# A change to a kernel

A Trainium2 kernel in raw Bass. Each change is traced through the code before it is run; then its result is given, and at the end why.

## The inputs

From the reference program:

~~~python
D_MODEL = 1024
BATCH = 1
SEQ = 512
DEPTH = 2
N_MIXERS = 2
HEAD_DIM = 64
V_DIM = 2 * HEAD_DIM
N_HEADS = D_MODEL // V_DIM
QK_WIDTH = N_HEADS * 2 * HEAD_DIM
V_WIDTH = N_HEADS * V_DIM
ROT_DIM = HEAD_DIM // 4
ROPE_THETA = 500000.0
Q_BLOCK = 128
CONV_WIDTH = 3
CONV_DIM = D_MODEL
D_FF = 4 * D_MODEL
EPS = 1e-6
N_ATTN = (DEPTH + 1) // 2
N_CONV = DEPTH // 2
N_A_LAYERS = DEPTH // 2
N_B_LAYERS = DEPTH - N_A_LAYERS
DN_ALPHA = (2 * DEPTH) ** 0.25
DN_BETA = (8 * DEPTH) ** -0.25
SSD_EXPAND = 2
SSD_D_INNER = SSD_EXPAND * D_MODEL
SSD_HEAD_DIM = 64
SSD_N_HEADS = SSD_D_INNER // SSD_HEAD_DIM
SSD_N_GROUPS = 8
SSD_HEADS_PER_GROUP = SSD_N_HEADS // SSD_N_GROUPS
SSD_D_STATE = 128
SSD_CONV = 4
SSD_CHUNK = 128
SSD_GN = SSD_N_GROUPS * SSD_D_STATE
SSD_CONV_DIM = SSD_D_INNER + 2 * SSD_GN
SSD_IN_DIM = 2 * SSD_D_INNER + 2 * SSD_GN + SSD_N_HEADS
SSD_DT_MIN = 0.001
SSD_DT_MAX = 0.1
MLA_N_HEADS = D_MODEL // 128
MLA_Q_RANK = 384
MLA_KV_RANK = 256
MLA_NOPE = 128
def setup_inputs(seed=0):
    out = dict(first_inputs(seed))
    for name, value in second_inputs(seed + 1).items():
        if name != "x":
            out[name + "_2"] = value
    return out
def setup_inputs(seed=0):
    import zlib
    import numpy as np
    out = dict(_drawn_inputs(seed))
    spreads = {}
    factors = {'attn_lambda_q2': 8.0,
     'norm_mlp_post': 3.092,
     'ssd_conv_b_2': 8.0,
     'ssd_D_2': 8.0,
     'ssd_norm_g_2': 8.0,
     'kv_norm_g_2': 8.0,
     'kv_up_k_2': 3.083,
     'q_down_proj_2': 2.676,
     'q_norm_g_2': 8.0,
     'q_up_proj_2': 2.731,
     'ffn_conv_b_2': 6.678}
    for name, (base, spread) in spreads.items():
        noise = np.random.default_rng([zlib.crc32(name.encode()), seed]).standard_normal(out[name].shape)
        drawn = base * np.exp(spread * noise) if base else spread * noise
        out[name] = __import__('jax').numpy.asarray(drawn.astype(out[name].dtype))
    for name, factor in factors.items():
        out[name] = (out[name] * factor).astype(out[name].dtype)
    return out
~~~

## The kernel

This version passes the check below. Parts that the changes do not touch are left out, as marked.

~~~python
import math
from contextlib import ExitStack, contextmanager
import numpy as np
import concourse.bass as bass
from concourse import mybir
F32 = mybir.dt.float32
F32R = mybir.dt.float32r
I32 = mybir.dt.int32
ACT = mybir.ActivationFunctionType
ALU = mybir.AluOpType
AX_X = mybir.AxisListType.X
P = 128
T = 512
TB = T // P
D = 1024
DT_ = D // P
# ... lines 17 to 23 left out
HALF_ROT = 8
# ... lines 25 to 37 left out
FFN_HALVES = (10, 12)
# ... lines 39 to 47 left out
    at, n = {}, 0
# ... lines 49 to 52 left out
        at[name] = n
# ... lines 54 to 56 left out
    at, n = {}, 0
    for name, k in (("ident", P), ("ones", P), ("rot2", P), ("causal", P), ("mask", P),
                    ("cos", T), ("sin", T)):
        at[name] = n
# ... lines 61 to 65 left out
        self.first = None
# ... lines 67 to 73 left out
        self.slot, self.k, self.width, self.source, self.use, self.freed = slot, k, width, source, use, freed
# ... lines 75 to 77 left out
def program(nc, a, out, sections=SECTIONS):
    ctx = ExitStack()
    V, NV = vector_columns()
    C, NC = constant_columns()
# ... lines 82 to 84 left out
    acc = sb("acc", [P, DT_, T])
# ... lines 86 to 105 left out
    ln = sb("ln", [P, 16])
    ps = ctx.enter_context(nc.psum_tensor("ps", [P, 8, T], F32))
    ident, ones = con[:, C["ident"]:C["ident"] + P], con[:, C["ones"]:C["ones"] + P]
    rot2 = con[:, C["rot2"]:C["rot2"] + P]
    ident_r, mask_r = cr[:, 0:P], cr[:, P:2 * P]
    causal = con[:, C["causal"]:C["causal"] + P].rearrange("p (a t) -> p a t", a=1).to_broadcast([P, 2, P])
    running = nc.dram_tensor("running", (SSD_H, RUN_W), F32, kind="Internal").ap()
    stat4, rstd4, half4 = sm[:, 0:4], sm[:, 4:8], sm[:, 8:12]
    lam = sm[:, 12:13]
    mx, nm, den, inv = sm[:, 16:24], sm[:, 24:32], sm[:, 32:40], sm[:, 40:48]
    oss, ovar, orstd = sm[:, 48:52], sm[:, 52:56], sm[:, 56:60]
    subg = sm[:, 60:61]
# ... lines 118 to 124 stand in the diff
        landed = [new(f"landed{k}") for k in range(RING)]
        hi_done = new("hi_done")
        lo_done = new("lo_done")
        multiplied = new("multiplied")
        gathered = new("gathered")
        sq_sum = new("sq_sum")
        shifted = new("shifted")
        ln_small = new("ln_small")
# ... lines 133 to 137 left out
        cross_stat = new("cross_stat")
        cross_var = new("cross_var")
        cross_rstd = new("cross_rstd")
        cross_bc = new("cross_bc")
# ... lines 142 to 154 left out
        normed = new("normed")
# ... lines 156 to 367 left out
        st.first = len(slabs)
# ... lines 369 to 379 left out
    def load_slabs(sp, first, end, behind=None):
        for n, slab in enumerate(slabs[first:end], first):
# ... lines 382 to 385 left out
            to = stg[:, slab.slot, 0:slab.k * slab.width].rearrange("p (k c) -> p k c", k=slab.k)
            width = slab.width // len(slab.source)
            for m, source in enumerate(slab.source):
                sp.dma_start(to[:, :, m * width:(m + 1) * width], source).then_inc(s.landed[slab.slot], 16)
            if behind:
                behind(sp, n)
    class Split:
# ... lines 393 to 401 left out
        def lo(self, pool, end):
            while self.lo_next < min(end, len(slabs)):
                slab = slabs[self.lo_next]
                pool.wait_ge(s.hi_done, self.lo_next + 1)
                w = slice(0, slab.k * slab.width)
                pool.tensor_tensor(wl[:, slab.slot, w], stg[:, slab.slot, w], wh[:, slab.slot, w].bitcast(F32),
                                   ALU.subtract).then_inc(s.lo_done, 1)
                self.lo_next += 1
    split = Split()
# ... lines 411 to 424 left out
    def multiply(pe, st, pos, i, po, xh, xl, x0, col0=0, m=P, first=True, last=True, signal=True, ready=None,
# ... lines 426 to 429 left out
        for j in range(j0, k):
# ... lines 431 to 433 left out
            end = product(pe, po, wh[:, slot, c:c + m], wl[:, slot, c:c + m], xh[:, x0 + j, :], xl[:, x0 + j, :],
                          first and j == 0, last and j == k - 1)
        if signal:
            end.then_inc(s.multiplied, 1)
    def multiply_together(pe, st, parts, i, h):
        for pos, _ in parts:
            pe.wait_ge(s.lo_done, st.at(pos, i) + 1)
        for j in range(DT_):
            h.ready(pe, j)
            for pos, po in parts:
                slot, width = slabs[st.at(pos, i)].slot, slabs[st.at(pos, i)].width
                w = slice(j * width, j * width + po.shape[0])
# ... lines 446 to 452 left out
    def tally(name, n):
        tallies[name] = tallies.get(name, 0) + n
        return tallies[name] - n
    class Dense:
        def __init__(self, st, xh, xl, parts, ready, kind, gather=None, from_parts=False, tail=0):
            self.gather, self.from_parts, self.tail = gather, from_parts, tail
            self.shift = gather == "sums"
            self.st, self.xh, self.xl, self.parts, self.ready, self.kind = st, xh, xl, parts, ready, kind
            self.tiles = len(st.slabs) // parts
            self.ring = 4 if tail else min(self.tiles, 4)
            self.bank = 4 if parts > 1 or (self.tiles > 4 and not tail) else 0
            self.full = DT_ - tail
            self.before = acc_before[0]
# ... lines 466 to 472 stand in the diff
        def order(self):
            return [(n, n // self.tiles, n % self.tiles) for n in range(self.full)]
        early, rows, ahead = 0, {}, False
        def part(self, pe, n, end):
            self.rows = dict(self.rows)
# ... lines 478 to 481 left out
            for j in range(j0, end):
                w = slice(j * P, (j + 1) * P)
# ... lines 484 to 486 left out
        def begin(self, count, banks, ahead=False):
# ... lines 488 to 496 left out
        def together(self, pe):
            for n in range(self.early):
                pe.wait_ge(s.lo_done, self.st.at(n, 0) + 1)
            for j in range(DT_):
                self.ready(pe, j)
                for n in range(self.early):
                    slab = slabs[self.st.at(n, 0)]
                    w = slice(j * P, (j + 1) * P)
# ... lines 505 to 532 left out
        def scalar(self, act):
# ... lines 534 to 536 left out
            for n, i, t in self.order():
                hi_after(act, st, (t + 1) * self.parts - 1, i)
                if self.gather == "squares":
                    act.wait_ge(s.acc_done, n + (SEED + self.before + 1))
                    act.wait_ge(s.sq_sum, n + (SEED + self.g0))
                    act.activation(tmp[:, 4 + n % 2, :], tile(acc, n), ACT.Square).then_inc(s.acc_sq, 1)
        def shift_sum(self, pe):
# ... lines 544 to 547 left out
            end.then_inc(s.cross_stat, 1)
        def shift_spread(self, pe):
            pe.wait_ge(s.cross_var, self.v0["cross_var"] + 1)
# ... lines 551 to 553 left out
            end.then_inc(s.cross_bc, 1)
        def shift_mean(self, dve):
            dve.wait_ge(s.cross_stat, self.v0["cross_stat"] + 1)
            dve.tensor_scalar(half_mean, ps[:, self.sum_bank, 0:4], 1.0 / (2 * P), None, ALU.mult)\
                .then_inc(s.cross_var, 1)
            dve.wait_ge(s.cross_bc, self.v0["cross_bc"] + 1)
        def shifts(self):
            return (2, 3, 4, 5, 0, 1, 6, 7) if self.ahead else (2, 0, 1, 3, 4, 5, 6, 7)
        def shift_tile(self, dve, n):
# ... lines 563 to 567 left out
            end.then_inc(s.shifted, 1)
        def wait_shift(self, eng, n):
            eng.wait_ge(s.shifted, self.sh0 + self.shifts().index(n) + 1)
# ... lines 571 to 574 left out
        def shifted_square(self, act, n):
# ... lines 576 to 582 left out
            act.wait_ge(s.sq_sum, SEED + self.g0 + k)
            act.activation(self.square_place(k), acc[:, n, :], ACT.Square).then_inc(s.acc_sq, 1)
        def shifted_sum(self, dve, n):
            k = self.square_order().index(n)
            dve.wait_ge(s.acc_sq, self.sq0 + k + 1)
            dve.wait_ge(s.sq_sum, SEED + self.g0 + k + 1)
            dve.tensor_tensor(gather2, gather2, self.square_place(k), ALU.add).then_inc(s.sq_sum, 1)
        def shifted_out(self, dve, n):
            wait_product(dve, self.st, (n % self.tiles + 1) * self.parts - 1, n // self.tiles)
# ... lines 592 to 594 left out
        def shifted_vector(self, dve):
            dve.memset(gather2, LN_EPS * D / P).then_inc(s.sq_sum, 1)
# ... lines 597 to 635 left out
        def shifted_gpsimd(self, pool):
# ... lines 637 to 648 left out
            pool.wait_ge(s.cross_stat, self.v0["cross_stat"] + 1)
# ... lines 650 to 657 left out
        def evict(self, dve, n, po, cols=slice(0, T)):
# ... lines 659 to 666 left out
        def vector(self, dve):
# ... lines 668 to 670 left out
            if self.gather:
                dve.memset(gather, 0.0).then_inc(s.sq_sum, 1)
            for j, i, t in self.order():
                wait_product(dve, st, (t + 1) * self.parts - 1, i)
# ... lines 675 to 683 left out
                if self.gather:
                    dve.wait_ge(s.acc_sq, j + (self.sq0 + 1))
                    src = tmp[:, 4 + j % 2, :]
                    dve.wait_ge(s.sq_sum, j + (SEED + self.g0 + 1))
                    dve.tensor_tensor(gather, gather, src, ALU.add).then_inc(s.sq_sum, 1)
# ... lines 689 to 696 left out
    class Up:
# ... lines 698 to 713 left out
        ahead, more = 4, 2
        first = 4
# ... lines 716 to 729 left out
        def vector(self, dve):
            for i in loop(dve, self.st.iters):
                for t in range(4):
# ... lines 733 to 736 left out
                    dve.tensor_tensor(tile(bl, 4 * i + t), tmp[:, 2 + t % 2, :],
                                      tile(bh, 4 * i + t).bitcast(F32), ALU.subtract).then_inc(s.hid_lo, 1)
# ... lines 739 to 749 left out
    def half_columns(half):
        return slice(half * T // 2, (half + 1) * T // 2)
    class Reduction:
# ... lines 753 to 755 left out
        def __init__(self, n, width, eps, bank, bank_in=7, squares=None):
# ... lines 757 to 765 left out
        def square(self, act, j, src, to):
            act.wait_ge(s.stat_used, SEED + self.s0 + j - 1)
            act.activation(tmp[:, to, :], src, ACT.Square).then_inc(s.stat_in, 1)
        def stat(self, pe, j):
            pe.wait_ge(s.stat_in, self.q0 + j + 1)
            src = tmp[:, 4 + j % 2, :]
# ... lines 772 to 779 left out
        def gpsimd(self, pool):
            pool.wait_ge(s.var_done, self.r + 1)
            pool.tensor_tensor(rstd4, stat4, half4, ALU.pow).then_inc(s.rstd_done, 1)
        def ready(self, eng):
            eng.wait_ge(s.bc_done, self.r + 1)
    class Deferred:
# ... lines 786 to 791 left out
        def square(self, act, j):
            if j > 1:
                act.wait_ge(s.pre_sum, self.a0 + j - 1)
            act.activation(tmp[:, 4 + j % 2, :], xT[:, j, :], ACT.Square).then_inc(s.pre_sq, 1)
        def add_up(self, pool, j):
# ... lines 797 to 799 left out
            else:
                pool.wait_ge(s.pre_sum, self.a0 + j)
                pool.tensor_tensor(gather, gather, tmp[:, 4 + j % 2, :], ALU.add).then_inc(s.pre_sum, 1)
        def stat(self, pe):
            pe.wait_ge(s.pre_sum, self.a0 + DT_)
# ... lines 805 to 808 left out
        def vector(self, dve):
            dve.wait_ge(s.pre_stat, self.s0 + 1)
            dve.tensor_scalar(r_two, ps[:, 7, 0:4], 1.0 / D, EPS, ALU.mult, ALU.add).then_inc(s.factor_done, 1)
# ... lines 812 to 830 left out
    class PreNorm:
# ... lines 832 to 839 left out
        def scalar(self, act):
# ... lines 841 to 847 left out
            for j in range(DT_):
                act.wait_ge(s.sq_sum, SEED + self.g0 + j)
                act.activation(tmp[:, 4 + j % 2, :], xT[:, j, :], ACT.Square).then_inc(s.acc_sq, 1)
            split.hi(act, 4)
        def vector(self, dve):
            dve.memset(gather, EPS * D / P).then_inc(s.sq_sum, 1)
            dve.wait_ge(s.vec_in, 16)
            for j in range(DT_):
                dve.wait_ge(s.h_hi, self.h + j + 1)
                dve.scalar_tensor_tensor(hl[:, j, :], xT[:, j, :], self.g(j), hh[:, j, :].bitcast(F32), ALU.mult,
                                         ALU.subtract).then_inc(s.h_lo, 1)
            for j in range(DT_):
                dve.wait_ge(s.acc_sq, self.sq0 + j + 1)
                dve.wait_ge(s.sq_sum, SEED + self.g0 + j + 1)
                dve.tensor_tensor(gather, gather, tmp[:, 4 + j % 2, :], ALU.add).then_inc(s.sq_sum, 1)
        def stat(self, pe):
            pe.wait_ge(s.const_r, 2)
            pe.wait_ge(s.sq_sum, SEED + self.g0 + DT_ + 1)
# ... lines 866 to 868 left out
            end.then_inc(s.cross_stat, 1)
        def variance(self, dve):
            dve.wait_ge(s.cross_stat, self.v0["cross_stat"] + 1)
            dve.tensor_scalar(stat4, ps[:, self.BANK, 0:4], 1.0 / D, None, ALU.mult).then_inc(s.cross_var, 1)
        def spread(self, pe):
            pe.wait_ge(s.cross_rstd, self.v0["cross_rstd"] + 1)
            for b in range(TB):
                end = pe.transpose(ps[:, self.BANK, b * P:(b + 1) * P], rstd4[:, b:b + 1].to_broadcast([P, P]), ident)
            end.then_inc(s.cross_bc, 1)
        def tables(self, dve):
            dve.wait_ge(s.cross_bc, self.v0["cross_bc"] + 1)
# ... lines 880 to 884 left out
        def gpsimd(self, pool):
            split.lo(pool, 3)
            pool.wait_ge(s.cross_var, self.v0["cross_var"] + 1)
            pool.tensor_tensor(rstd4, stat4, half4, ALU.pow).then_inc(s.cross_rstd, 1)
        def ready(self, pe, k):
            pe.wait_ge(s.h_lo, self.h + k + 1)
    class Crossing:
        STAT, SPREAD = (5, 9)
# ... lines 893 to 909 left out
        def number(self, half, n):
            return half * len(self.tail) + n - self.tail[0]
        def tail_products(self, pe, half):
            d = self.dense
            st, cols = d.st, half_columns(half)
            for n in self.tail:
# ... lines 916 to 919 left out
                for q in range(d.parts):
# ... lines 921 to 923 left out
                    for j in range(slab.k):
# ... lines 925 to 927 left out
                        if j == slab.k - 1:
                            if half == 1:
                                end.then_inc(s.multiplied, 1)
                            elif q == d.parts - 1:
# ... lines 932 to 934 left out
        def bank_free(self, pe, half, n):
            d = self.dense
            users = [m + 1 for m in range(d.full) if d.bank_of(m) == self.bank[half, n]]
            pe.wait_ge(s.acc_done, SEED + d.before + max(users, default=1))
            if d.shift and d.parts == 1 and not d.ahead:
                for k in range(d.full - 2, d.full):
                    if self.bank[half, n] == 5 + k % 2:
                        pe.wait_ge(s.sq_sum, SEED + d.g0 + k + 2)
        def head_products(self, pe, half):
            parts = self.next.head(pe)
            cols = half_columns(half)
            if half == 0:
                for k, _ in parts:
                    pe.wait_ge(s.lo_done, k + 1)
            first = self.next.first if half == 1 else len(parts)
            for some in (parts[:first], parts[first:]):
                for j in range(DT_ if some else 0):
                    pe.wait_ge(s.h_lo, self.then.h + half * DT_ + j + 1)
                    for k, po in some:
                        slab = slabs[k]
                        w = slice(j * slab.width, j * slab.width + po.shape[0])
# ... lines 956 to 959 left out
                    if some[0] is parts[0]:
                        yield j
                    elif j == 2:
                        self.next.turn_in(pe)
        def tensor(self, pe):
            for _ in self.tail_products(pe, 0):
                pass
# ... lines 967 to 983 stand in the diff
            bank, cols, k = self.bank[half, n], half_columns(half), self.number(half, n)
            act.wait_ge(s.tail_acc, self.e0 + k + 1)
            act.activation(ps[:, bank, cols], acc[:, n, cols], ACT.Square).then_inc(s.acc_sq, 1)
        def scalar(self, act):
            split.hi(act, self.split_at + self.ahead())
# ... lines 989 to 996 left out
            if self.next:
                split.hi(act, self.split_at + self.ahead() + 1)
            for j in range(DT_):
                self.high(act, 1, j)
            if self.next:
                split.hi(act, self.split_at + self.ahead() + self.next.more)
        def ahead(self):
            return self.next.ahead if self.next else 0
        def tail_out(self, dve, half, n):
            d, k = self.dense, self.number(half, n)
            if half == 0:
                dve.wait_ge(s.tail_mm, self.m0 + k + 1)
            else:
                wait_product(dve, d.st, (n % d.tiles + 1) * d.parts - 1, n // d.tiles)
            cols = half_columns(half)
            d.evict(dve, n, ps[:, self.bank[half, n], cols], cols).then_inc(s.tail_acc, 1)
        def tail_sum(self, dve, half, n):
            k, cols = self.number(half, n), half_columns(half)
            dve.wait_ge(s.acc_sq, self.q0 + k + 1)
            dve.wait_ge(s.sq_sum, self.a0 + k)
            room = self.squares[:, cols]
            dve.tensor_tensor(room, room, ps[:, self.bank[half, n], cols], ALU.add).then_inc(s.sq_sum, 1)
        def vector(self, dve):
            for n in self.tail:
# ... lines 1021 to 1032 stand in the diff
                    if half == 0 and j == 0 and self.next:
                        self.first_value(dve)
                    out, total, factor = (1, 2, 5) if self.next else (0, 1, 3)
                    if half == 0 and j == out:
                        for n in self.tail[:-1]:
                            self.tail_sum(dve, 1, n)
                        self.tail_out(dve, 1, DT_ - 1)
                    if half == 0 and j == total:
# ... lines 1041 to 1049 stand in the diff
            pool.wait_ge(s.cross_var, self.v1 + half + 1)
            pool.tensor_tensor(rstd4[:, b], stat4[:, b], half4[:, b], ALU.pow).then_inc(s.cross_rstd, 1)
        def low(self, eng, half, j):
            cols = half_columns(half)
            eng.wait_ge(s.h_hi, self.then.h + half * DT_ + j + 1)
# ... lines 1055 to 1062 stand in the diff
            pool.wait_ge(s.h_lo, self.then.h + 1)
            for j in range(1, DT_):
                self.low(pool, 0, j)
                if j == 3:
                    self.power(pool, 1)
            split.lo(pool, self.split_at + self.ahead() + 1)
            for j in range(DT_):
                self.low(pool, 1, j)
            split.lo(pool, self.split_at + self.ahead() + self.next.more)
        def done(self, eng, j, half=1):
            eng.wait_ge(s.x_new, self.x + half * DT_ + j + 1)
    class SquareCrossing(Crossing):
        squares = gather
        def __init__(self, gain, layer, dense, then, factor=None):
            super().__init__(gain, layer, dense, then())
            self.factor = factor
            self.s1, self.v1, self.b1 = tally("cross_stat", 2), tally("cross_var", 2), tally("cross_bc", 2)
            self.n = tally("norm", 2 * DT_)
        def stat(self, pe, half):
            bank = self.bank[half, DT_ - 1]
            pe.wait_ge(s.sq_sum, self.a0 + self.number(half, DT_ - 1) + 1)
# ... lines 1084 to 1086 left out
            end.then_inc(s.cross_stat, 1)
        def spread(self, pe, half):
            bank = self.bank[half, DT_ - 1]
            pe.wait_ge(s.cross_rstd, self.r0 + half + 1)
            for b in (2 * half, 2 * half + 1):
                end = pe.transpose(ps[:, bank, b * P:(b + 1) * P], rstd4[:, b:b + 1].to_broadcast([P, P]), ident)
            end.then_inc(s.cross_bc, 1)
        def source(self, j):
            return acc[:, j, :] if self.then.gain else xT[:, j, :]
        def high(self, act, half, j):
            cols = half_columns(half)
# ... lines 1098 to 1109 left out
        def first_low(self, dve):
# ... lines 1111 to 1113 left out
            cols = half_columns(0)
            dve.wait_ge(s.h_hi, self.then.h + 1)
            dve.scalar_tensor_tensor(hl[:, 0, cols], xT[:, 0, cols], v(self.then.gain, self.then.layer * DT_),
                                     hh[:, 0, cols].bitcast(F32), ALU.mult, ALU.subtract).then_inc(s.h_lo, 1)
        def variance(self, dve, half):
            dve.wait_ge(s.cross_stat, self.s1 + half + 1)
            b = slice(2 * half, 2 * half + 2)
            sums = ps[:, self.bank[half, DT_ - 1], half * T // 2 + 2 * half:half * T // 2 + 2 * half + 2]
            if self.factor:
                self.factor.wait_factor(dve)
                dve.scalar_tensor_tensor(stat4[:, b], sums, 1.0 / D, r_four[:, b], ALU.mult,
                                         ALU.add).then_inc(s.cross_var, 1)
            else:
                dve.tensor_scalar(stat4[:, b], sums, 1.0 / D, EPS, ALU.mult, ALU.add).then_inc(s.cross_var, 1)
        def first(self, dve, half, j):
            cols = half_columns(half)
            if j == 0:
                dve.wait_ge(s.cross_bc, self.b1 + half + 1)
            room = ps[:, self.scratch, 256 * (j % 2):256 * (j % 2) + 256]
            dve.scalar_tensor_tensor(room, acc[:, j, cols], v(self.gain, self.layer * DT_ + j),
                                     ps[:, self.bank[half, DT_ - 1], cols], ALU.mult, ALU.mult).then_inc(s.normed, 1)
        def second(self, dve, half, j):
            cols, k = half_columns(half), half * DT_ + j
            room = ps[:, self.scratch, 256 * (j % 2):256 * (j % 2) + 256]
            dve.wait_ge(s.normed, self.n + k + 1)
            dve.tensor_tensor(xT[:, j, cols], xT[:, j, cols], room, ALU.add).then_inc(s.x_new, 1)
    class LayerCrossing(Crossing):
        squares = gather2
        def __init__(self, gain, bias, layer, dense, last=False):
# ... lines 1143 to 1149 stand in the diff
            tally("gathered", dense.summed())
            self.h = 0 if last else self.then.h
        def bank_free(self, pe, half, n):
            super().bank_free(pe, half, n)
            if self.dense.parts == 1 and (half, n) == (1, DT_ - 1):
                pe.wait_ge(s.shifted, self.dense.sh0 + DT_)
        def stat(self, pe, half):
            n0 = half * T // 2
            parts = [(gather, 0)] + [(acc[:, n, :], 0) for n in range(self.dense.summed(), DT_)] + [(gather2, 2)]
            pe.wait_ge(s.gathered, self.f1)
            for k, (src, to) in enumerate(parts):
                if k == 1:
                    pe.wait_ge(s.tail_acc, self.e0 + self.number(half, DT_ - 1) + 1)
                if src is gather2:
                    pe.wait_ge(s.sq_sum, self.a0 + self.number(half, DT_ - 1) + 1)
                for b in range(2):
                    c = n0 + b * P
# ... lines 1167 to 1189 stand in the diff
                if k == 0:
                    return
            act.activation(xT[:, j, cols], acc[:, j, cols], ACT.Identity, bias=b, scale=g).then_inc(s.x_new, 1)
# ... lines 1193 to 1199 stand in the diff
        def low(self, eng, half, j):
            self.done(eng, j, half)
            super().low(eng, half, j)
        def variance(self, dve, half):
            dve.wait_ge(s.cross_stat, self.s1 + half + 1)
# ... lines 1205 to 1233 stand in the diff
    SCORE = {(c, 3): (c, 0) for c in range(2)} | {(c, 2): (2 + c, 0) for c in range(2)}
    SCORE |= {(c, 0): (2 + c, 384) for c in range(2)} | {(c, 1): (4, 256 * c) for c in range(2)}
    def score_place(h, c, b):
        return (6, 0) if (c, b) == (1, 1) and 0 < h < HEADS - 1 else SCORE[c, b]
    POFF = {0: 0, 1: 128, 2: 384, 3: 768}
    def attended(eng_transpose, src, done):
        for kt in (0, 1, 3, 2):
            bank, off = TRI[kt]
            for b in range(kt, TB):
                end = eng_transpose(ps[:, bank, off + (b - kt) * P:off + (b - kt + 1) * P],
                                    src[:, POFF[b] + kt * P:POFF[b] + (kt + 1) * P], ident)
            if kt != 1:
                end.then_inc(done, 1)
    class DiffAttention:
        V_, Q_, K_, A_ = 8, 9, 10, 11
# ... lines 1249 to 1254 left out
        def score_products(self, pe, h, b, components=(0, 1)):
            for q, k in ((bh, bh), (bh, bl), (bl, bh)):
                for c in components:
                    bank, off = score_place(h, c, b)
                    rows = slice(64 * c, 64 * c + 64)
# ... lines 1260 to 1298 left out
        def rotate(self, sp, h, c):
# ... lines 1300 to 1304 left out
            for base in (0, 64):
                for half in range(2):
                    to, src = (slice(base + x * HALF_ROT, base + (x + 1) * HALF_ROT) for x in (half, 1 - half))
                    sp.dma_start(tmp[to, 3 + c, :], tmp[src, c, :]).then_inc(s.rotated[c], 16)
# ... lines 1309 to 1387 left out
        def v_hi(self, act, h):
            act.wait_ge(s.vt_done, h + 1)
            act.wait_ge(s.cross_rstd, 1)
            for b in range(TB):
                k = slice(b * P, (b + 1) * P)
                act.activation(bh[:, self.V_, k], ps[:, 7, k], ACT.Copy, scale=rstd4[:, b:b + 1]).then_inc(s.v_hi, 1)
# ... lines 1394 to 1449 left out
        def probs_lo(self, dve, h):
            for b in range(3):
                dve.wait_ge(s.at_hi, 3 * h + b + 1)
                w = slice(0, TRI_W[b])
                dve.tensor_tensor(bl[:, self.A_ + b, w], ps[:, b, w], bh[:, self.A_ + b, w].bitcast(F32),
                                  ALU.subtract).then_inc(s.at_lo, 1)
# ... lines 1456 to 1470 left out
        def qk_lo(self, dve, h):
            dve.wait_ge(s.qk_hi, 2 * h + 1)
            dve.tensor_tensor(bl[:, self.Q_, :], tmp[:, 0, :], bh[:, self.Q_, :].bitcast(F32),
                              ALU.subtract).then_inc(s.qk_lo, 1)
            dve.wait_ge(s.qk_hi, 2 * h + 2)
            dve.tensor_tensor(bl[:, self.K_, :], tmp[:, 1, :], bh[:, self.K_, :].bitcast(F32),
                              ALU.subtract).then_inc(s.qk_lo, 1)
        def v_low(self, dve, h):
            dve.wait_ge(s.v_hi, TB * h + TB)
            for b in range(TB):
                k = slice(b * P, (b + 1) * P)
                dve.scalar_tensor_tensor(bl[:, self.V_, k], ps[:, 7, k], rstd4[:, b:b + 1],
                                         bh[:, self.V_, k].bitcast(F32), ALU.mult, ALU.subtract).then_inc(s.v_lo, 1)
        def out_lo(self, dve, h):
            dve.wait_ge(s.ot_hi, h + 1)
            dve.scalar_tensor_tensor(tile(bl, h), ps[:, 7, :], subg, tile(bh, h).bitcast(F32),
                                     ALU.mult, ALU.subtract).then_inc(s.ot_lo, 1)
# ... lines 1488 to 1523 left out
    class ShortConv:
# ... lines 1525 to 1542 left out
        ahead, more = 4, 2
        first = 3
# ... lines 1545 to 1584 left out
        def vector(self, dve):
# ... lines 1586 to 1588 left out
            for i in loop(dve, 4):
                for u in range(2):
# ... lines 1591 to 1609 left out
                    dve.tensor_tensor(tile(bl, 2 * i + u), t0, tile(bh, 2 * i + u).bitcast(F32),
                                      ALU.subtract).then_inc(s.hid_lo, 1)
# ... lines 1612 to 1614 left out
    class GatedUp:
# ... lines 1616 to 1622 left out
        ahead, more = 4, 2
        first = 4
# ... lines 1625 to 1648 left out
        def vector(self, dve):
            for i in loop(dve, self.st.iters):
                for u in range(2):
# ... lines 1652 to 1665 left out
                    dve.tensor_tensor(tile(bl, 2 * i + u), value, tile(bh, 2 * i + u).bitcast(F32),
                                      ALU.subtract).then_inc(s.hid_lo, 1)
        def gpsimd(self, pool):
            lo_stage(pool, self.st)
    class Latents:
# ... lines 1671 to 1681 left out
        def tensor(self, pe):
# ... lines 1683 to 1690 left out
            number = self.st.at(5, 0)
            slab = slabs[number]
            pe.wait_ge(s.lo_done, number + 1)
# ... lines 1694 to 1702 left out
        def spread(self, pe):
            pe.wait_ge(s.cross_rstd, self.v0["cross_rstd"] + 1)
            for b in range(TB):
                end = pe.transpose(ps[:, 6, b * P:(b + 1) * P], rstd4[:, b:b + 1].to_broadcast([P, P]), ident)
            end.then_inc(s.cross_bc, 1)
        def query_sums(self, pe):
            pe.wait_ge(s.cross_var, self.v0["cross_var"] + 1)
# ... lines 1710 to 1714 left out
        ahead, more = 4, 2
        first = 4
# ... lines 1717 to 1752 left out
        def q_low(self, dve, n, j):
            dve.wait_ge(s.kvq_hi, n)
            dve.scalar_tensor_tensor(hl[:, j, :], ps[:, self.Q_BANK[j], :], v("q_g", j), hh[:, j, :].bitcast(F32),
                                     ALU.mult, ALU.subtract).then_inc(s.kvq_lo, 1)
        def vector(self, dve):
# ... lines 1758 to 1781 left out
            dve.tensor_scalar(stat4, ps[:, 7, 0:4], 1.0 / KV_RANK, EPS, ALU.mult, ALU.add).then_inc(s.cross_var, 1)
# ... lines 1783 to 1785 left out
            dve.wait_ge(s.cross_bc, self.b0 + 1)
# ... lines 1787 to 1791 left out
            for j in range(2):
                dve.wait_ge(s.kvq_hi, 3 + j)
                dve.tensor_tensor(bl[:, self.KV + j, :], acc[:, j, :], bh[:, self.KV + j, :].bitcast(F32),
                                  ALU.subtract).then_inc(s.kvq_lo, 1)
# ... lines 1796 to 1800 left out
            for e in range(2):
                rows = slice(64 * e, 64 * e + 64)
                dve.wait_ge(s.kvq_hi, 6 + e)
                dve.tensor_tensor(hl[rows, 5 + e, :], acc[rows, 2, :], hh[rows, 5 + e, :].bitcast(F32),
                                  ALU.subtract).then_inc(s.kvq_lo, 1)
        def query_variance(self, dve):
            dve.wait_ge(s.stat_used, SEED + self.q.s0 + 3)
            dve.tensor_scalar(ovar, ps[:, 7, 0:4], 1.0 / Q_RANK, EPS, ALU.mult, ALU.add).then_inc(s.cross_var, 1)
        def query_scale(self, dve):
            dve.wait_ge(s.cross_rstd, self.v0["cross_rstd"] + 2)
            dve.tensor_scalar(self.q_scale, orstd, self.scale, None, ALU.mult).then_inc(s.m_scale, 1)
            dve.wait_ge(s.m_scale, 1)
        def gpsimd(self, pool):
            split.lo(pool, self.st.end)
            pool.wait_ge(s.cross_var, self.v0["cross_var"] + 1)
            pool.tensor_tensor(rstd4, stat4, half4, ALU.pow).then_inc(s.cross_rstd, 1)
# ... lines 1817 to 1822 left out
            pool.wait_ge(s.cross_var, self.v0["cross_var"] + 2)
            pool.tensor_tensor(orstd, ovar, half4, ALU.pow).then_inc(s.cross_rstd, 1)
    class LatentAttention:
        QN, QR, KN, A_ = 8, 9, 10, 12
        V_ = (11, 15)
# ... lines 1828 to 1843 left out
        def number(self, kind, n):
            st, pos, i = self.weights(kind, n)
            return st.at(pos, i)
# ... lines 1847 to 1854 left out
        def project_value(self, pe, p):
            if p:
                pe.wait_ge(s.m_rope, 3 * p + 1)
            number = self.number("value", p)
            slab = slabs[number]
            slot, k, width = slab.slot, slab.k, slab.width
            pe.wait_ge(s.lo_done, number + 1)
# ... lines 1862 to 1898 left out
        def tensor(self, pe):
# ... lines 1900 to 1907 left out
            pe.wait_ge(s.cross_var, self.lat.v0["cross_var"] + 2)
# ... lines 1909 to 1967 left out
        def value_views(self):
            for n, bank in enumerate(self.V_BANK):
                for e in range(2):
                    src = ps[:, bank, :].rearrange("p (b e c) -> p b e c", b=2, e=2)[:, :, e, :]
                    to = [x[:, self.V_[e], n * 256:(n + 1) * 256].rearrange("p (b c) -> p b c", b=2) for x in (bh, bl)]
                    yield src, to[0], to[1]
        def v_hi(self, act, p):
            wait_product(act, *self.weights("value", p))
            for src, hi, _ in self.value_views():
                act.activation(hi, src, ACT.Copy).then_inc(s.m_v_hi, 1)
# ... lines 1978 to 2021 left out
        def low(self, dve, h, n, t, src):
            dve.wait_ge(s.m_hi, 2 * h + n + 1)
            dve.tensor_tensor(bl[:, t, :], src, bh[:, t, :].bitcast(F32), ALU.subtract).then_inc(s.m_lo, 1)
        def v_low(self, dve, p):
            for n, (src, hi, lo) in enumerate(self.value_views()):
                dve.wait_ge(s.m_v_hi, 4 * p + 2 * (n // 2) + 2)
                dve.tensor_tensor(lo, src, hi.bitcast(F32), ALU.subtract).then_inc(s.m_v_lo, 1)
# ... lines 2029 to 2034 left out
        def rope_low(self, dve, p):
            dve.wait_ge(s.m_r_hi, p + 1)
            dve.tensor_tensor(bl[:, self.QR, :], tmp[:, 0, :], bh[:, self.QR, :].bitcast(F32),
                              ALU.subtract).then_inc(s.m_r_lo, 1)
        def probs_lo(self, dve, h):
            for b in range(3):
                dve.wait_ge(s.m_at_hi, 3 * h + b + 1)
                w = slice(0, TRI_W[b])
                dve.tensor_tensor(bl[:, self.A_ + b, w], ps[:, b, w], bh[:, self.A_ + b, w].bitcast(F32),
                                  ALU.subtract).then_inc(s.m_at_lo, 1)
        def out_lo(self, dve, h):
            dve.wait_ge(s.m_out_hi, h + 1)
            dve.tensor_tensor(tile(bl, h), ps[:, 3, :], tile(bh, h).bitcast(F32), ALU.subtract).then_inc(s.m_out_lo, 1)
# ... lines 2048 to 2077 left out
    class StepSizes:
# ... lines 2079 to 2082 left out
        ahead, more = 4, 1
        first = 2
# ... lines 2085 to 2158 left out
    class Ssd:
# ... lines 2160 to 2287 left out
        def scaled(self, act, i, n):
            j = i + self.g0
            wait_product(act, self.st, n, i - self.i0)
            if j and n == 0:
                act.wait_ge(s.bc_lo, 2 * j - 1)
            elif j and n == 2:
                act.wait_ge(s.sc_silu, 4 * j - 1)
            elif j:
                act.wait_ge(s.z_silu, 2 * j + (SEED + n // 2 - 1))
            act.activation(tmp[:, 1 + n, :], ps[:, self.bank_of(i, n), :], ACT.Identity, bias=self.conv_col(i, n, 4),
                           scale=self.conv_col(i, n, 3)).then_inc(s.sc_scaled, 1)
# ... lines 2299 to 2643 left out
    for n, section in enumerate(sections):
# ... lines 2645 to 2666 left out
        elif section.startswith("mlp"):
            layer = int(section[-1])
            norm = h
            for half in range(2):
                up, down = st_mlp[layer, half]
                hid = hidden_before[0]
                first = add(Up(up, h, norm=half == 0))
# ... lines 2674 to 2679 left out
        elif section.startswith("ffn"):
            layer = int(section[-1])
            for half in range(2):
                up, down = st_ffn[layer, half]
                hid = hidden_before[0]
                first = add(GatedUp(up, layer, half * FFN_HALVES[0], h))
# ... lines 2686 to 2753 left out
    at, n = vector_columns()
# ... lines 2755 to 2783 left out
    at, n = constant_columns()
# ... lines 2785 to 2801 left out
        for half in range(2):
# ... lines 2803 to 2823 left out
~~~

## The check

Each version is built for the chip and then run in the instruction-level simulator with its race detector on. The run must end, and the outputs must be finite and agree with the reference within bounds. A version can fail by a data race, a semaphore race, a deadlock, NaN or inf, wrong values, a read of memory that it has not written, or a refusal by the build. The simulator fills memory that was never written with NaN and refuses most reads of bytes that still belong to an earlier tile.

## Change 1, to the kernel above

~~~diff
--- before.py
+++ after.py
@@ -118,7 +118,7 @@
     gather, gather2 = cb[:, 2, :], cb[:, 1, :]
     r_two, r_four, r_sum = fac[:, 0:4], fac[:, 4:8], fac[:, 8:12]
     lam2 = sm[:, 61:63]
-    half_mean, shift_left, shift_sq, shift_scaled = (ln[:, 4 * k:4 * k + 4] for k in range(4))
+    half_mean, shift_left, shift_sq = (ln[:, 4 * k:4 * k + 4] for k in range(3))
     def new(name):
         return ctx.enter_context(nc.semaphore(name))
     class s:
@@ -466,7 +466,7 @@
             acc_before[0] += self.full
             if self.shift:
                 self.f0, self.sh0 = next_tally("gathered"), tally("shifted", DT_)
-                self.v0 = {x: tally(x, 3) for x in ("cross_stat", "cross_var", "cross_bc")}
+                self.v0 = {x: tally(x, n) for x, n in (("cross_stat", 3), ("cross_var", 3), ("cross_bc", 5))}
                 self.sum_bank = 3 if parts > 1 else 7
             self.g0 = tally("sq_sum", self.full + 1 + 2 * tail) if gather else 0
             self.sq0 = tally("acc_sq", self.full + 2 * tail) if gather else 0
@@ -967,17 +967,22 @@
             for n, _ in enumerate(self.tail_products(pe, 1)):
                 if n == self.STAT:
                     self.stat(pe, 0)
+                if n == self.STAT + 2:
+                    self.spread_mean(pe, 0)
                 if n == self.SPREAD:
                     self.spread(pe, 0)
             pe.wait_ge(s.acc_done, SEED + self.dense.before + self.dense.full)
             if not self.next:
                 self.stat(pe, 1)
+                self.spread_mean(pe, 1)
                 self.spread(pe, 1)
                 return
             for half in range(2):
                 for j in self.head_products(pe, half):
                     if half == 0 and j == 1:
                         self.stat(pe, 1)
+                    if half == 0 and j == 2:
+                        self.spread_mean(pe, 1)
                     if half == 0 and j == 4:
                         self.spread(pe, 1)
         def tail_square(self, act, half, n):
@@ -1021,12 +1026,14 @@
                 self.tail_out(dve, 0, n)
                 self.tail_sum(dve, 0, n)
             self.variance(dve, 0)
-            self.scaled(dve, 0)
+            for j in range(self.early_firsts):
+                self.first(dve, 0, j)
             for n in self.tail[:-1]:
                 self.tail_out(dve, 1, n)
             for half in range(2):
                 for j in range(DT_):
-                    self.first(dve, half, j)
+                    if half or j >= self.early_firsts:
+                        self.first(dve, half, j)
                     if half == 0 and j == 1 and self.next:
                         self.first_low(dve)
                     self.second(dve, half, j)
@@ -1041,9 +1048,8 @@
                         self.tail_sum(dve, 1, DT_ - 1)
                     if half == 0 and j == factor:
                         self.variance(dve, 1)
-                if half == 0:
-                    self.scaled(dve, 1)
-        def scaled(self, dve, half):
+        early_firsts = 0
+        def spread_mean(self, pe, half):
             pass
         def power(self, pool, half):
             b = slice(2 * half, 2 * half + 2)
@@ -1055,8 +1061,13 @@
             eng.tensor_tensor(hl[:, j, cols], self.source(j)[:, cols], hh[:, j, cols].bitcast(F32),
                               ALU.subtract).then_inc(s.h_lo, 1)
         def gpsimd(self, pool):
-            split.lo(pool, self.split_at + self.ahead())
-            self.power(pool, 0)
+            if self.dense.ahead:
+                split.lo(pool, self.split_at + self.ahead() - 1)
+                self.power(pool, 0)
+                split.lo(pool, self.split_at + self.ahead())
+            else:
+                split.lo(pool, self.split_at + self.ahead())
+                self.power(pool, 0)
             if not self.next:
                 self.power(pool, 1)
                 return
@@ -1143,7 +1154,8 @@
             super().__init__(gain, layer, dense, None if last else Plain())
             self.bias = bias
             self.s1, self.v1, self.b1 = (dense.v0[x] + 1 for x in ("cross_stat", "cross_var", "cross_bc"))
-            self.n, self.l0 = tally("norm", 4 * DT_), tally("ln_small", 6)
+            self.n, self.c0 = tally("norm", 2 * DT_), tally("shifted", 2 * DT_)
+            self.l0 = tally("ln_small", 4)
             self.f1 = dense.f0 + dense.summed()
             if dense.ahead:
                 self.STAT, self.SPREAD = 11, 15
@@ -1167,23 +1179,31 @@
                     end = pe.matmul(self.sums(half, to + b), src[:, c:c + P], ones[:, 0:1],
                                     start=k == 0 and b == 0, stop=k > len(parts) - 3, skip_group_check=True)
             end.then_inc(s.cross_stat, 1)
+        early_firsts = 2
+        def spread_half(self, pe, half, src, to):
+            for b in range(2):
+                c = 2 * half + b
+                end = pe.transpose(to[:, b * P:(b + 1) * P], src[:, c:c + 1].to_broadcast([P, P]), ident)
+            return end
+        def mean(self, half):
+            bank = self.bank[half, DT_ - 1] if half else 5 if self.dense.parts > 1 else self.bank[0, DT_ - 2]
+            return ps[:, bank, half_columns(1 - half)]
+        def rstd(self, half):
+            return ps[:, self.bank[half, DT_ - 1], half_columns(half)]
+        def spread_mean(self, pe, half):
+            pe.wait_ge(s.ln_small, self.l0 + 2 * half + 1)
+            self.spread_half(pe, half, shift_left, self.mean(half)).then_inc(s.cross_bc, 1)
         def spread(self, pe, half):
-            bank = self.bank[half, DT_ - 1]
-            pe.wait_ge(s.ln_small, self.l0 + 3 * half + 3)
-            for src, at in ((rstd4, half), (shift_scaled, 1 - half)):
-                for b in range(2):
-                    c = 2 * half + b
-                    end = pe.transpose(ps[:, bank, at * T // 2 + b * P:at * T // 2 + (b + 1) * P],
-                                       src[:, c:c + 1].to_broadcast([P, P]), ident)
-            end.then_inc(s.cross_bc, 1)
+            pe.wait_ge(s.cross_rstd, self.r0 + half + 1)
+            self.spread_half(pe, half, rstd4, self.rstd(half)).then_inc(s.cross_bc, 1)
         def sums(self, half, first, count=1):
-            bank, at = 6 if self.dense.parts > 1 else self.bank[0, DT_ - 2] if half else 0, T // 2 + 4 * half + first
+            bank, at = 6 if self.dense.parts > 1 else self.bank[1, DT_ - 2] if half else 0, T // 2 + 4 * half + first
             return ps[:, bank, at:at + count]
         def source(self, j):
             return xT[:, j, :]
         def high(self, act, half, j):
             cols, k = half_columns(half), half * DT_ + j
-            act.wait_ge(s.normed, self.n + 2 * k + 2)
+            act.wait_ge(s.normed, self.n + k + 1)
             g, b = v(self.gain, self.layer * DT_ + j), v(self.bias, self.layer * DT_ + j)
             if self.next:
                 act.activation(hh[:, j, cols], acc[:, j, cols], ACT.Identity, bias=b, scale=g).then_inc(s.h_hi, 1)
@@ -1193,7 +1213,7 @@
         def first_value(self, dve):
             cols = half_columns(0)
             g, b = v(self.gain, self.layer * DT_), v(self.bias, self.layer * DT_)
-            dve.wait_ge(s.normed, self.n + 2)
+            dve.wait_ge(s.normed, self.n + 1)
             dve.tensor_scalar(xT[:, 0, cols], acc[:, 0, cols], g, b, ALU.mult, ALU.add).then_inc(s.x_new, 1)
         def first_low(self, dve):
             self.low(dve, 0, 0)
@@ -1205,29 +1225,24 @@
             b = slice(2 * half, 2 * half + 2)
             dve.tensor_scalar(shift_left[:, b], self.sums(half, 0, 2), 1.0 / D, None, ALU.mult)\
                 .then_inc(s.ln_small, 1)
-            dve.wait_ge(s.ln_small, self.l0 + 3 * half + 1)
+            dve.wait_ge(s.ln_small, self.l0 + 2 * half + 1)
             dve.scalar_tensor_tensor(shift_sq[:, b], self.sums(half, 0, 2), 1.0 / D, shift_left[:, b], ALU.mult,
                                      ALU.mult).then_inc(s.ln_small, 1)
-            dve.wait_ge(s.ln_small, self.l0 + 3 * half + 2)
+            dve.wait_ge(s.ln_small, self.l0 + 2 * half + 2)
             dve.scalar_tensor_tensor(stat4[:, b], self.sums(half, 2, 2), 1.0 / D, shift_sq[:, b], ALU.mult,
                                      ALU.subtract).then_inc(s.cross_var, 1)
-        def scaled(self, dve, half):
-            b = slice(2 * half, 2 * half + 2)
-            dve.wait_ge(s.cross_rstd, self.r0 + half + 1)
-            dve.scalar_tensor_tensor(shift_scaled[:, b], self.sums(half, 0, 2), 1.0 / D, rstd4[:, b], ALU.mult,
-                                     ALU.mult).then_inc(s.ln_small, 1)
         def first(self, dve, half, j):
-            cols = half_columns(half)
             if j == 0:
-                dve.wait_ge(s.cross_bc, self.b1 + half + 1)
-            m = acc[:, j, cols]
-            dve.tensor_tensor(m, m, ps[:, self.bank[half, DT_ - 1], cols], ALU.mult).then_inc(s.normed, 1)
+                dve.wait_ge(s.cross_bc, self.b1 + (4 if half else 1))
+            m = acc[:, j, half_columns(half)]
+            dve.tensor_tensor(m, m, self.mean(half), ALU.subtract).then_inc(s.shifted, 1)
         def second(self, dve, half, j):
-            cols, k = half_columns(half), half * DT_ + j
-            m = acc[:, j, cols]
-            dve.wait_ge(s.normed, self.n + 2 * k + 1)
-            dve.tensor_tensor(m, m, ps[:, self.bank[half, DT_ - 1], half_columns(1 - half)],
-                              ALU.subtract).then_inc(s.normed, 1)
+            k = half * DT_ + j
+            m = acc[:, j, half_columns(half)]
+            if j == 0:
+                dve.wait_ge(s.cross_bc, self.b1 + 2 * half + 2)
+            dve.wait_ge(s.shifted, self.c0 + k + 1)
+            dve.tensor_tensor(m, m, self.rstd(half), ALU.mult).then_inc(s.normed, 1)
     ORDER = (3, 2, 0, 1)
     SCORED = {3: (1, 2), 2: (5, 6), 0: (5, 6), 1: (8, 8)}
     MAXED = {3: 1, 2: 3, 0: 3, 1: 4}
~~~

### Trace

1. The hunks in order.
 - `ln` views: `shift_scaled` is dropped, three views remain (columns 0 to 11).
 - `Dense`: the `cross_bc` tally rises from 3 to 5.
 - `tensor`: `spread_mean(0)` comes at `STAT + 2`. `spread_mean(1)` comes at head j == 2, or after `stat(1)` if there is no next section.
 - `vector`: `early_firsts` are pulled ahead of the half-1 `tail_out`, and `scaled` is gone.
 - `gpsimd`: `power(0)` moves between two `split.lo` calls for `dense.ahead`.
 - `LayerCrossing.__init__`: `norm` tally 16, `shifted` tally 16 more, `ln_small` 4.
 - `spread`, `mean`, `rstd`, `sums`: new PSUM places for `mean(0)` and `sums(1)`. `sums(1)` moves from `bank[0, DT_ - 2]` to `bank[1, DT_ - 2]` when parts is 1.
 - `high`, `first_value`, `variance`, `first`, `second`: new counts. The centring now precedes the scaling.

2. Does `cross_bc` add up? The dense shift gives one increment (`shift_spread`). The crossing gives `spread_mean(0)`, `spread(0)`, `spread_mean(1)`, `spread(1)`, in that order on PE, so b1+1 to b1+4. `first(0,0)` waits b1+1, `second(0,0)` b1+2, `first(1,0)` b1+4, `second(1,0)` 2+2 = b1+4. Five are tallied and five are made.

3. Does `ln_small` add up? `variance(0)` makes l0+1 and l0+2, `variance(1)` l0+3 and l0+4. `spread_mean(half)` waits l0+1 and l0+3, each being the write of `shift_left`. `stat4` goes through `cross_var` to `power`, and `spread` waits `cross_rstd` r0+half+1. The removed third increment has no remaining waiter.

4. `shifted`: the dense uses sh0+1 to sh0+8, and the crossing takes c0 after it. `first` in program order is (0,0), (0,1), then j = 2 to 7, then half 1, so k = 0 to 15 in order. `second(0,0)` waits c0+1, `second(0,2)` c0+3, `second(1,7)` c0+16. `normed` gets one increment per `second`; `high` waits n+k+1, and `first_value` n+1 after `second(0,0)`. These agree.

5. Can the new waits lock? For half 0, PE runs `stat(0)`, then `spread_mean(0)` two steps later, which needs only DVE's `variance(0)`. DVE then waits b1+1 in the early `first`, which PE has given. Half-1 tail products continue, and no printed wait there needs DVE to go past the early firsts.
 With a next section, PE stops at head j == 2 for l0+3, from `variance(1)` after `second(0,5)`. DVE reaches that with half-0 broadcasts only and with `stat(1)`, which PE issued at j == 1. Pool gives `power(1)` after `low(0,3)`, which needs ACT and DVE, not PE. No cycle is visible. In the ahead case `power(0)` moves before one slab of `split.lo`, which then waits behind it; the half-1 tail products do not need that slab.

6. Arithmetic: formerly acc·rstd − mean·rstd, now (acc − mean)·rstd. The same value. `first` reads `acc` in SBUF and one PSUM operand, and so does `second`, which meets the rule of one PSUM tensor input per VectorE instruction.

7. PSUM places for half 0. `mean(0)` lies in columns 256 to 511 of `bank[0,6]` (parts 1) or bank 5; `rstd(0)` in columns 0 to 255 of `bank[0,7]`. While PE writes `rstd(0)`, DVE reads `mean(0)` in the early firsts. The Trainium skill's PSUM page makes a PE write against a VectorE read of one bank a collision; here the banks must differ, and by the names they do. The bank table is among the left-out lines 893 to 909, so whether another tile shares `bank[0,6]` cannot be settled here.

8. PSUM places for half 1. `mean(1)` and `rstd(1)` share `bank[1,7]`, but `first(1,0)` waits b1+4, after both writes.

9. Now `sums(1)` with parts 1: bank `bank[1,6]`, columns 256 + 4 + first, thus 260 to 263. Who else uses `bank[1,6]`, columns 256 to 511? `tail_square(1,6)` writes squares there: `act.activation(ps[:, bank, cols], acc[:, n, cols], ACT.Square)` with `cols` = 256 to 511. `tail_sum(1,6)` reads them: `dve.tensor_tensor(room, room, ps[:, self.bank[half, n], cols], ALU.add)`. So the sums overlay four columns of the squares. Formerly they were in the other half of `bank[0,6]`, columns no half-0 square uses.

10. Is the overwrite ordered after that read? `stat(1)` waits `s.gathered` f1, then at k == 0 issues the two `gather` matmuls into columns 260 and 261, b == 0 with `start`. Only at k == 1 does it wait `tail_acc` for (1,7), and only for `gather2` does it wait `sq_sum`.
 The k == 1 wait would cover `tail_sum(1,6)`, because `tail_out(1,7)` follows it on DVE. The k == 0 matmuls come before that wait.

11. Does the head supply the order instead? `stat(1)` follows head j == 1, which waits `h_lo` then.h+2. That comes from Pool's `low(0,1)`, after ACT's `high(0,1)`, after `second(0,1)` (n+2). On DVE at j == 1 the order is `first_low`, `second(0,1)`, then `tail_sum(1, n)` for `self.tail[:-1]`, then `tail_out(1,7)`. So the chain ends at `second(0,1)`, and `tail_sum(1,6)` comes after it. `gathered` f1 counts the sums of the first tiles and says nothing of the tail squares. The `acc_done` wait covers only the `full` tiles.

12. So PE's write to columns 260 and 261 of `bank[1,6]` and DVE's read of the squares are unordered by the printed lines. In time DVE probably reads first, since the path through ACT, Pool and the head products is longer, but nothing holds it. On the chip it would also be a same-bank PE write against a VectorE read.
 With no next section and parts 1 it would be looser still: only `acc_done` and `gathered` stand before the k == 0 matmuls.

13. Does this path exist? The class tests `self.dense.parts == 1` in `bank_free` and `dense.ahead` in `__init__`, so a one-part dense seems to reach it. For parts above 1 the sums stay in bank 6 as before. `next.head(pe)` and lines 956 to 959 are left out; a wait there on DVE's `tail_sum` could close the gap, but none is printed.

14. Weighing: the counts and the queue orders close, and no deadlock or wrong formula appears. What stands open is the k == 0 matmul of `stat(1)` into `bank[1, DT_ - 2]`, columns 260 and 261, against `tail_sum(1, 6)`. The forecast is a data race reported there; wrong values would only follow on a schedule where PE gets ahead. The doubt left is an unseen wait in the head and the unseen bank table.

Verdict before the run: it fails with a data race (chance of passing: 35 in 100).

### Result

The version failed with a data race.

~~~text
PsumBankConflict: PSUM bank conflict (core 0): PE WRITE(ps) and the earlier DVE READ(ps) both use PSUM bank 6, partitions 0-31, and nothing orders them: the earlier instruction is DVE instruction #1286 and engine PE is only synchronized with DVE instructions through #1285.
Prior Instruction I-8482 : DVE TensorTensor wait:S[sq_sum]>=68 out=[dt.float32@cb_set+768:[[1536, 128], [1, 256]]] in=[dt.float32@cb_set+768:[[1536, 128], [1, 256]], dt.float32@ps_set+3328:[[4096, 128], [1, 256]]] op=AluOpType.add  update:S[sq_sum]++1
Current Instruction I-18818 :  PE Matmult wait:S[gathered]>=4 out=[dt.float32@ps_set+3332:[[4096, 128], [1, 1]]] in=[dt.float32@con_set+128:[[512, 128], [1, 1]], dt.float32@cb_set+1280:[[1536, 128], [1, 128]]] start_tensor_calc=True stop_tensor_calc=False tile_size=(128, 128) tile_position=(0, 0) 
~~~

## Trying a fix

Steps 9 to 12 found this. DVE #1286, waiting `sq_sum` >= 68, reads `ps_set+3328`: bank 6, column 256, the squares in `tail_sum(1, 6)`. PE writes `ps_set+3332`, column 260, through `sums(1)`, ordered only through #1285. The first matmul of `stat(1)` must wait for that sum.

~~~diff
--- before.py
+++ after.py
@@ -1170,4 +1170,6 @@
             parts = [(gather, 0)] + [(acc[:, n, :], 0) for n in range(self.dense.summed(), DT_)] + [(gather2, 2)]
             pe.wait_ge(s.gathered, self.f1)
+            if half:
+                pe.wait_ge(s.sq_sum, self.a0 + self.number(half, DT_ - 2) + 1)
             for k, (src, to) in enumerate(parts):
                 if k == 1:
~~~

The new count is exactly the increment of `tail_sum(1, 6)`, 69 here, so the read ends before PE writes. No new cycle arises: the existing k == 1 wait already needs `tail_out(1, 7)`, which follows that sum on DVE, and the added matmul order feeds nothing before it. No semaphore total changes. The left-out bank table may still hide a conflict around `mean(0)`, in bank 5 or `bank[0, 6]`; success is more likely than not. Chance of passing: 72 in 100.

The patched version passed the check.

The pass confirms that the wait orders the reported pair; the patched version was not run on a chip. The patch cures the fault and keeps the change. In half 1 the `gather` matmuls can no longer precede `tail_sum(1, 6)`. Its test is `if half:`, so multi-part layers wait too, where the change left the sums' bank alone. Naming the reader `tail_sum(1, 6)` rested on the left-out bank table.

## Why change 1 failed

The deciding rule is in the message and in the Trainium skill's PSUM page: a TensorE write and a VectorE access to one bank and quadrant must be ordered. In the passing kernel the half-1 sums of one-part layers lay in `self.bank[0, DT_ - 2]`, a place the half-1 squares presumably do not use; the bank table is not printed. A run on a chip would go wrong whenever the two overlap (not run).

The trace in hindsight. Steps 9 to 11 decided it, and they hold.

Step 12 is false in "only `acc_done` and `gathered` stand before the k == 0 matmuls": without a next section PE has also passed `spread_mean(0)`'s `ln_small` wait, `spread(0)`'s `cross_rstd` wait and, likely, the `shifted` wait in `bank_free`. None of these follows `tail_sum(1,6)`, so the conclusion stands.

Steps 7 and 13 rested on the left-out bank table and head lines. The result settles that no unseen wait closes this gap. That the failing layer has one part is inferred: the sums lie in bank 6 for more parts too, but there the change moved neither them nor the order of `stat(1)` against `tail_sum(1, 6)`, and the kernel before the change passed. The other bank sharing doubted in step 7 met no objection when the patched version passed in the simulator, which says nothing of the chip.

To carry over. When a change moves PSUM sums into a bank that other engines still use as scratch, check that the first matmul of the group, not only a later one, is ordered after the other engines' earlier reads and writes of that bank in the same quadrants, by a wait of its own or through a chain of other waits.
